# A change to a kernel

A Trainium2 kernel in Tile for eight cores. Each change is traced through the code before it is run; then its result is given, and at the end why.

## The inputs

From the reference program:

~~~python
D_MODEL = 1024
BATCH = 1
SEQ = 256
DEPTH = 2
CHUNK = 64
D_MIX = D_MODEL
N_SUB = 3
EPS = 1e-6
D_FF = ((8 * D_MODEL // 3 + 127) // 128) * 128
M_HEADS = 4
M_DQK = D_MODEL // 16
M_DV = D_MODEL // 8
M_WIDTH = M_HEADS * M_DV
GATE_CAP = 15.0
CONV_WIDTH = D_MODEL // 4
CONV_K = 3
A_HEADS = 4
A_KV_HEADS = 2
A_GROUP = A_HEADS // A_KV_HEADS
A_DH = D_MODEL // 16
A_WIDTH = A_HEADS * A_DH
WINDOW = 128
WIN_CHUNKS = WINDOW // CHUNK
N_BUCKETS = 32
MAX_DISTANCE = 128
SPLIT_SIZES = (M_HEADS * M_DQK, M_HEADS * M_DQK, M_WIDTH, M_HEADS, M_HEADS, M_WIDTH,
               CONV_WIDTH, CONV_WIDTH, CONV_WIDTH,
               A_HEADS * A_DH, A_KV_HEADS * A_DH, A_KV_HEADS * A_DH)
P_IN = sum(SPLIT_SIZES)
kernel_name = 'hybrid_mlstm_conv_swa_block'
_drawn_inputs = setup_float32
def setup_float32(seed: int = 0) -> dict:
    key = jax.random.key(0)
    ks = jax.random.split(key, 18)
    f32 = jnp.float32
    D = D_MODEL
    def nrm(k, shape, scale):
        return jax.random.normal(k, shape, f32) * scale
    return {
        'x': nrm(ks[0], (BATCH, SEQ, D), 1.0),
        'c': nrm(ks[1], (BATCH, D), 1.0),
        'ada_w': nrm(ks[2], (DEPTH, D, N_SUB * 3 * D), 0.5 * D ** -0.5),
        'ada_b': nrm(ks[3], (DEPTH, N_SUB * 3 * D), 0.01),
        'norm_pre': 1.0 + nrm(ks[4], (DEPTH, N_SUB, D), 0.05),
        'norm_post': 1.0 + nrm(ks[5], (DEPTH, N_SUB, D), 0.05),
        'ffn_w_gate': nrm(ks[6], (DEPTH, 2, D, D_FF), D ** -0.5),
        'ffn_w_up': nrm(ks[7], (DEPTH, 2, D, D_FF), D ** -0.5),
        'ffn_w_down': nrm(ks[8], (DEPTH, 2, D_FF, D), D_FF ** -0.5),
        'w_in': nrm(ks[9], (DEPTH, D, P_IN), D ** -0.5),
        'mlstm_igate_bias': nrm(ks[10], (DEPTH, M_HEADS), 0.1),
        'mlstm_fgate_bias': jnp.linspace(3.0, 6.0, M_HEADS, dtype=f32)[None, :]
                            + nrm(ks[11], (DEPTH, M_HEADS), 0.1),
        'mlstm_head_norm': 1.0 + nrm(ks[12], (DEPTH, M_WIDTH), 0.05),
        'conv_w': nrm(ks[13], (DEPTH, CONV_K, CONV_WIDTH), CONV_K ** -0.5),
        'attn_sinks': nrm(ks[14], (DEPTH, A_HEADS), 0.5),
        'rel_bias_table': nrm(ks[15], (N_BUCKETS, A_HEADS), 0.5),
        'w_out': nrm(ks[16], (DEPTH, D_MIX, D), D_MIX ** -0.5),
    }
def setup_float32(seed=0):
    import zlib
    import numpy as np
    out = dict(_drawn_inputs(seed))
    spreads = {}
    factors = {'mlstm_igate_bias': 64.0, 'attn_sinks': 8.0}
    for name, (base, spread) in spreads.items():
        noise = np.random.default_rng([zlib.crc32(name.encode()), seed]).standard_normal(out[name].shape)
        drawn = base * np.exp(spread * noise) if base else spread * noise
        out[name] = jnp.asarray(drawn.astype(out[name].dtype))
    for name, factor in factors.items():
        out[name] = (out[name] * factor).astype(out[name].dtype)
    return out
def setup_inputs():
    return {k: jnp.asarray(v).astype(jnp.bfloat16) for k, v in setup_float32(0).items()}
~~~

## The kernel

This version passes the check below. Lines that stand in the diff are not repeated here, as marked.

~~~python
import ml_dtypes
import numpy as np
import concourse.bass as bass
from concourse import mybir
BF = mybir.dt.bfloat16
F32 = mybir.dt.float32
I32 = mybir.dt.int32
A = mybir.AluOpType
AF = mybir.ActivationFunctionType
AX = mybir.AxisListType
RG = [list(range(8))]
EPS = 1e-6
NB = 2
T = 128
DFF = 2816
FS = DFF // 8
FBLK = [(0, 128), (128, 128), (256, 96)]
MAGIC = float(0x5F3759DF)
def input_shard_spec():
    c = ("core_a", "core_b", "hbm")
    return {
# ... lines 22 to 27 stand in the diff
    large = 8 + (np.log(np.maximum(n, 1) / 8) / np.log(128 / 8) * 8).astype(np.int32)
    large = np.minimum(large, 15)
    return (rel > 0).astype(np.int32) * 16 + np.where(n < 8, n, large)
def _consts():
    ident = np.eye(128, dtype=np.float32)
    s = np.arange(128)
    tri = np.where(s[:, None] > s[None, :], 1e30, 0.0).astype(np.float32)
    i = np.arange(128)[:, None]
    j = np.arange(256)[None, :]
    kc, qc = j // 64 - 2, i // 64
    amask = np.where((kc == qc) | (kc == qc - 1), 0.0, -1e30).astype(np.float32)
    rel = np.arange(384) - 255
    oh = (np.arange(32)[:, None] == _bucket(rel)[None, :]).astype(np.float32)
    return ident, tri, amask, oh
def kernel(tc, ins, outs):
    nc = tc.nc
    V, S, PE, SP, G = nc.vector, nc.scalar, nc.tensor, nc.sync, nc.gpsimd
    out = outs[0]
    pid = nc.partition_id()
    own = bass.ds(pid * 128, 128)
    from contextlib import ExitStack
    with ExitStack() as es:
        cst = es.enter_context(tc.sbuf_pool(name="cst", bufs=1))
        wk = es.enter_context(tc.sbuf_pool(name="wk", bufs=2))
        psp = es.enter_context(tc.psum_pool(name="psp", bufs=1))
        drp = nc.dram_tensor("bias_scratch", [2, 128, 384], BF)
        def bank(tag, bufs, dt=F32):
            return psp.tile([128, 512 if dt == F32 else 1024], dt, name="ps_" + tag, tag=tag, bufs=bufs)
        def pa():
            return bank("A", 3)
        def pb():
            return bank("B", 2)
        def py_():
            return bank("Y", 2)
        c_id, c_tri, c_am, c_oh = _consts()
        identf = cst.tile([128, 128], F32, name="identf")
        trim = cst.tile([128, 128], F32, name="trim")
        am = cst.tile([128, 256], F32, name="am")
# ... lines 66 to 95 stand in the diff
            wu.append(cst.tile([128, 8, FS], BF, name=f"wu{s}"))
# ... lines 97 to 115 stand in the diff
        sk = cst.tile([128, 2, 2], F32, name="sk")
        tb_ = cst.tile([32, 2], BF, name="tb_")
        h4 = pid % 4
        g2 = pid % 2
        for l in range(2):
            S.dma_start(out=gb_b[:, l, 0:1], in_=ins["mlstm_igate_bias"][l:l + 1, bass.ds(h4, 1)].to_broadcast([128, 1]))
# ... lines 122 to 137 stand in the diff
                    ld(128, 128, pid * 128 + (1800 - 512))
                    ld(256, 128, pid * 128 + (2056 - 512))
                with c2.Else():
                    ld(0, 128, pid * 128 + (2312 - 768))
# ... lines 142 to 222 stand in the diff
                inc = cc.remote_dma_broadcast_einops(dst, src, remote_sem=r, repeat="R p f -> S p R f")
                cc.wait_inc(r, inc, acquire=[dst])
        def alltoall(dst, src):
            with tc.collective(replica_groups=RG, shared_outs=[dst], sems=1) as cc:
# ... lines 227 to 311 stand in the diff
        Gc = [cst.tile([128, 256], F32, name=f"Gc{l}") for l in range(2)]
        Mx = [cst.tile([128, 256], F32, name=f"Mx{l}") for l in range(2)]
        acol = [cst.tile([128, 2], F32, name=f"acol{l}") for l in range(2)]
        uc = [cst.tile([128, 258], F32, name=f"uc{l}") for l in range(2)]
        akT = [cst.tile([128, 256], BF, name=f"akT{l}") for l in range(2)]
# ... lines 317 to 325 stand in the diff
            for h in range(2):
                p = pa()
                PE.matmul(p[:, 0:384], lhsT=tb_[:, h:h + 1].to_broadcast([32, 128]), rhs=ohb[:], start=True, stop=True)
                rb = wk.tile([128, 384], BF, name="rb")
                V.tensor_copy(rb[:], p[:, 0:384])
                S.dma_start(out=drp[h], in_=rb[:])
                bb = wk.tile([128, 256], BF, name="bb")
                src = bass.AP(drp, h * 128 * 384 + 127, [[383, 128], [1, 256]])
                S.dma_start(out=bb[:], in_=src)
                V.tensor_tensor(bias[:, h], bb[:], am[:], op=A.add)
        def make_wrep(l):
# ... lines 337 to 372 stand in the diff
            V.scalar_tensor_tensor(jk[:], ab[:], 1.0, identf[:], op0=A.mult, op1=A.mult, accum_out=acol[l][:, b:b + 1])
# ... lines 374 to 408 stand in the diff
            V.tensor_tensor(da[:], da[:], fl[:], op=A.max)
            V.scalar_tensor_tensor(da[:], da[:], EPS, da[:], op0=A.mult, op1=A.mult)
# ... lines 411 to 459 stand in the diff
                m = wk.tile([128, 4], F32, name="m")
                V.tensor_reduce(m[:, 0:1], ss[:, 0:nk], axis=AX.X, op=A.max)
                V.tensor_scalar(m[:, 1:2], m[:, 0:1], sk[:, l, h:h + 1], -1.0, op0=A.max, op1=A.mult)
                rr = wk.tile([128, 4], F32, name="rr")
                S.activation(ss[:, 0:nk], ss[:, 0:nk], AF.Exp, bias=m[:, 1:2], accum_out=rr[:, 0:1])
                S.activation(rr[:, 1:2], sk[:, l, h:h + 1], AF.Exp, bias=m[:, 1:2])
                V.tensor_tensor(rr[:, 2:3], rr[:, 0:1], rr[:, 1:2], op=A.add)
                V.reciprocal(rr[:, 3:4], rr[:, 2:3])
                pp = wk.tile([128, 256], BF, name="pp")
                V.tensor_scalar(pp[:, 0:nk], ss[:, 0:nk], rr[:, 3:4], None, op0=A.mult)
                pt = bank("T", 1, BF)
                for j in range(b + 1):
                    PE.transpose(pt[:, j * 128:j * 128 + 128], pp[:, j * 128:j * 128 + 128], ident[:])
                pT = wk.tile([128, 256], BF, name="pT")
                V.tensor_copy(pT[:, 0:nk], pt[:, 0:nk])
                for j in range(b + 1):
                    c0 = 64 if h == 0 else 0
                    PE.matmul(po[:, 0:128], lhsT=vz[l][:, j, c0:c0 + 128], rhs=pT[:, j * 128:j * 128 + 128], start=first, stop=h == 1 and j == b)
                    first = False
# ... lines 479 to 552 stand in the diff
~~~

## The check

Each version is built for the chip and then run in the instruction-level simulator with its race detector on. The run must end, and the outputs must be finite and agree with the reference within bounds. A version can fail by a data race, a semaphore race, a deadlock, NaN or inf, wrong values, a read of memory that it has not written, or a refusal by the build. The simulator fills memory that was never written with NaN and refuses most reads of bytes that still belong to an earlier tile. Tile gives a tile its slot at its first write; tiles of one tag take their slots in the order in which the code first writes them, while other ready work may be reordered; a deadlock over slots is found when the kernel is built.

## Change 1, to the kernel above

~~~diff
--- before.py
+++ after.py
@@ -22,6 +22,7 @@
         "ffn_w_gate": (None, None, None, c),
         "ffn_w_up": (None, None, None, c),
         "ffn_w_down": (None, None, c, None),
+        "w_out": (None, c, None),
     }
 def _bucket(rel):
     n = np.abs(rel)
@@ -66,30 +67,42 @@
         ohb = cst.tile([32, 384], BF, name="ohb")
         ident = cst.tile([128, 128], BF, name="ident")
         ones = cst.tile([128, 128], BF, name="ones")
-        sixt = cst.tile([128, 128], BF, name="sixt")
+        o1024 = cst.tile([128, 128], BF, name="o1024")
         o128 = cst.tile([128, 128], BF, name="o128")
-        scol = cst.tile([128, 4], BF, name="scol")
         onesf = cst.tile([128, 128], F32, name="onesf")
         zerof = cst.tile([128, 128], F32, name="zerof")
-        cT = cst.tile([128, 8], BF, name="cT")
+        kc = cst.tile([128, 2], F32, name="kc")
+        V.memset(kc[:, 0:1], EPS)
+        V.memset(kc[:, 1:2], 15.0)
+        chain = []
+        def load(out, in_):
+            d = SP.dma_start(out=out, in_=in_)
+            chain.append(d)
+            if len(chain) > 14:
+                tc.add_manual_dep(
+                    d.ins, chain[-3].ins.name,
+                    mybir.DependencyInfo(mybir.DependencyClass.Sync, mybir.DependencyReason.DATA),
+                    reason="pace",
+                )
         c8 = cst.tile([8, 128], BF, name="c8")
         S.dma_start(out=c8[:], in_=ins["c"].rearrange("a (k p) -> (a k) p", p=128))
-        S.dma_start(out=identf[:], in_=nc.inline_tensor(c_id, name="k_ident")[:, :])
-        vr = cst.tile([38, 128], BF, name="vr")
-        S.dma_start(out=vr[0:18], in_=ins["ada_b"].rearrange("l (j f) -> (l j) f", f=1024)[:, own])
-        S.dma_start(out=vr[18:24], in_=ins["norm_pre"].rearrange("l s f -> (l s) f")[:, own])
-        S.dma_start(out=vr[24:30], in_=ins["norm_post"].rearrange("l s f -> (l s) f")[:, own])
-        S.dma_start(out=vr[30:32], in_=ins["mlstm_head_norm"][:, bass.ds((pid % 4) * 128, 128)])
-        S.dma_start(out=vr[32:38], in_=ins["conv_w"].rearrange("l k f -> (l k) f")[:, bass.ds((pid % 2) * 128, 128)])
-        adw = [cst.tile([128, 8, 9, 128], BF, name=f"adw{l}") for l in range(2)]
-        def load_ada(l, j):
-            SP.dma_start(out=adw[l][:, :, j], in_=ins["ada_w"][l].rearrange("(k p) (j f) -> p k j f", p=128, f=1024)[:, :, j, own])
-        for j in range(3):
-            load_ada(0, j)
-        xo = cst.tile([128, 2, 128], BF, name="xo")
-        SP.dma_start(out=xo[:], in_=ins["x"][0].rearrange("(b p) f -> p b f", p=128)[:, :, own])
-        xfull = cst.tile([128, 2, 1024], BF, name="xfull")
-        SP.dma_start(out=xfull[:], in_=ins["x"][0].rearrange("(b p) f -> p b f", p=128))
+        S.dma_start(out=ident[:], in_=nc.inline_tensor(c_id.astype(ml_dtypes.bfloat16), name="k_ident")[:, :])
+        xs = cst.tile([32, 1024], BF, name="xs")
+        for b in range(NB):
+            S.dma_start(out=xs[b * 16:b * 16 + 16], in_=ins["x"][0, bass.ds(pid * 16 + b * 128, 16)])
+        vr0 = cst.tile([96, 128], BF, name="vr0")
+        vr1 = cst.tile([80, 128], BF, name="vr1")
+        vr2 = cst.tile([72, 128], BF, name="vr2")
+        S.dma_start(out=vr0[0:48], in_=ins["norm_pre"].rearrange("l s (k p) -> (l s k) p", p=128))
+        S.dma_start(out=vr0[48:96], in_=ins["norm_post"].rearrange("l s (k p) -> (l s k) p", p=128))
+        S.dma_start(out=vr1[0:72], in_=ins["ada_b"][0].rearrange("(k p) -> k p", p=128))
+        adw = [cst.tile([128, 3, 8, 384], BF, name=f"adw{l}") for l in range(2)]
+        def load_ada(l, i):
+            src = ins["ada_w"][l].rearrange("(k p) f -> p k f", p=128)
+            for hk in range(2):
+                k = slice(hk * 4, hk * 4 + 4)
+                load(adw[l][:, i, k], src[:, k, bass.ds(pid * 384 + i * 3072, 384)])
+        load_ada(0, 0)
         wg, wu, wd = [], [], []
         for s in range(4):
             wg.append(cst.tile([128, 8, FS], BF, name=f"wg{s}"))
@@ -97,19 +110,20 @@
             wd.append(cst.tile([128, 3, 1024], BF, name=f"wd{s}"))
         def load_ffn(s):
             l, i = divmod(s, 2)
-            SP.dma_start(out=wg[s][:], in_=ins["ffn_w_gate"][l, i].rearrange("(k p) f -> p k f", p=128))
-            SP.dma_start(out=wu[s][:], in_=ins["ffn_w_up"][l, i].rearrange("(k p) f -> p k f", p=128))
-            SP.dma_start(out=wd[s][:, 0:2], in_=ins["ffn_w_down"][l, i, 0:256].rearrange("(k p) f -> p k f", p=128))
-            SP.dma_start(out=wd[s][0:96, 2], in_=ins["ffn_w_down"][l, i, 256:352])
+            for w, n in ((wg, "ffn_w_gate"), (wu, "ffn_w_up")):
+                for hk in range(2):
+                    k = slice(hk * 4, hk * 4 + 4)
+                    load(w[s][:, k], ins[n][l, i].rearrange("(k p) f -> p k f", p=128)[:, k])
+            load(wd[s][:, 0:2], ins["ffn_w_down"][l, i, 0:256].rearrange("(k p) f -> p k f", p=128))
+            load(wd[s][0:96, 2], ins["ffn_w_down"][l, i, 256:352])
         load_ffn(0)
+        S.dma_start(out=vr1[72:74], in_=ins["mlstm_head_norm"][:, bass.ds((pid % 4) * 128, 128)])
+        S.dma_start(out=vr1[74:80], in_=ins["conv_w"].rearrange("l k f -> (l k) f")[:, bass.ds((pid % 2) * 128, 128)])
+        S.dma_start(out=vr2[:], in_=ins["ada_b"][1].rearrange("(k p) -> k p", p=128))
+        S.dma_start(out=identf[:], in_=nc.inline_tensor(c_id, name="k_identf")[:, :])
         S.dma_start(out=trim[:], in_=nc.inline_tensor(c_tri, name="k_tri")[:, :])
         S.dma_start(out=am[:], in_=nc.inline_tensor(c_am, name="k_am")[:, :])
         S.dma_start(out=ohb[:], in_=nc.inline_tensor(c_oh.astype(ml_dtypes.bfloat16), name="k_oh")[:, :])
-        for j in range(3, 9):
-            load_ada(0, j)
-        win = [cst.tile([128, 8, 384], BF, name=f"win{l}") for l in range(2)]
-        w8 = [cst.tile([128, 8, 8], BF, name=f"w8{l}") for l in range(2)]
-        wo = [cst.tile([128, 8, 128], BF, name=f"wo{l}") for l in range(2)]
         gb = cst.tile([128, 2, 2], F32, name="gb")
         gb_b = cst.tile([128, 2, 2], BF, name="gb_b")
         sk_b = cst.tile([128, 2, 2], BF, name="sk_b")
@@ -122,16 +136,19 @@
             S.dma_start(out=gb_b[:, l, 1:2], in_=ins["mlstm_fgate_bias"][l:l + 1, bass.ds(h4, 1)].to_broadcast([128, 1]))
             S.dma_start(out=sk_b[:, l], in_=ins["attn_sinks"][l:l + 1, bass.ds(g2 * 2, 2)].to_broadcast([128, 2]))
         S.dma_start(out=tb_[:], in_=ins["rel_bias_table"][:, bass.ds(g2 * 2, 2)])
+        win = [cst.tile([128, 8, 384], BF, name=f"win{l}") for l in range(2)]
+        w8 = [cst.tile([128, 8, 8], BF, name=f"w8{l}") for l in range(2)]
+        wo = [cst.tile([128, 1024], BF, name=f"wo{l}") for l in range(2)]
         def load_win(l):
             src = ins["w_in"][l].rearrange("(k p) f -> p k f", p=128)
             def ld(c0, n, off):
                 SP.dma_start(out=win[l][:, :, c0:c0 + n], in_=src[:, :, bass.ds(off, n)])
-            SP.dma_start(out=w8[l][:], in_=src[:, :, 1024:1032])
+            load(w8[l][:], src[:, :, 1024:1032])
             with tc.If(pid < 4) as c1:
                 ld(0, 64, pid * 64)
                 ld(64, 64, pid * 64 + 256)
-                ld(128, 128, pid * 128 + 512)
-                ld(256, 128, pid * 128 + 1032)
+                ld(128, 128, pid * 128 + 1032)
+                ld(256, 128, pid * 128 + 512)
             with c1.Else():
                 with tc.If(pid < 6) as c2:
                     ld(0, 128, pid * 128 + (1544 - 512))
@@ -142,81 +159,47 @@
                     ld(128, 64, pid * 64 + (2568 - 384))
                     ld(192, 64, pid * 64 + (2568 - 384))
                     ld(256, 64, pid * 64 + (2696 - 384))
-            SP.dma_start(out=wo[l][:], in_=ins["w_out"][l].rearrange("(k p) f -> p k f", p=128)[:, :, own])
+                    ld(320, 64, pid * 64 + (2696 - 384))
+            load(wo[l][:], ins["w_out"][l])
         load_win(0)
+        load_ada(0, 1)
+        load_ada(0, 2)
         load_ffn(1)
-        for j in range(9):
-            load_ada(1, j)
+        for i in range(3):
+            load_ada(1, i)
         load_ffn(2)
         load_win(1)
         load_ffn(3)
-        V.tensor_copy(ident[:], identf[:])
         V.memset(ones[:], 1.0)
-        V.memset(sixt[:], 1.0 / 16)
+        V.memset(o1024[:], 1.0 / 1024)
         V.memset(o128[:], 1.0 / 128)
         V.memset(onesf[:], 1.0)
         V.memset(zerof[:], 0.0)
-        V.memset(scol[:, 0:1], 1.0)
-        V.memset(scol[:, 1:2], 1.0)
-        V.memset(scol[:, 2:3], 2.0 / 16)
-        V.memset(scol[:, 3:4], 1.0 / 256)
+        def sigmoid(o, x, scale=-1.0):
+            S.activation(o, x, AF.Exp, scale=scale)
+            S.activation(o, o, AF.Ln, bias=1.0)
+            S.activation(o, o, AF.Exp, scale=-1.0)
+        cT = cst.tile([128, 8], BF, name="cT")
         pt = bank("T", 1, BF)
         PE.transpose(pt[:, 0:8], c8[:], ident[0:8, 0:8])
-        S.activation(cT[:], pt[:, 0:8], AF.Silu)
-        pt = bank("T", 1, BF)
-        PE.transpose(pt[:, 0:38], vr[:], ident[0:38, 0:38])
-        vc = cst.tile([128, 38], F32, name="vc")
-        V.tensor_copy(vc[:], pt[:, 0:38])
-        for l in range(2):
-            for i in (0, 2):
-                col = 24 + 3 * l + i
-                V.tensor_scalar(vc[:, col:col + 1], vc[:, col:col + 1], 0.5, None, op0=A.mult)
-        V.tensor_scalar(vc[:, 30:32], vc[:, 30:32], 0.5, None, op0=A.mult)
-        av = cst.tile([128, 6], F32, name="av")
-        bv = cst.tile([128, 6], F32, name="bv")
-        cv = cst.tile([128, 6], F32, name="cv")
-        def mods(s):
-            l, i = divmod(s, 3)
-            pm = py_()
-            for q in range(3):
-                j = 3 * i + q
-                for k in range(8):
-                    PE.matmul(pm[:, q:q + 1], lhsT=adw[l][:, k, j], rhs=cT[:, k:k + 1], start=k == 0, stop=k == 7)
-            mm = wk.tile([128, 3], F32, name="mm")
-            V.tensor_tensor(mm[:], pm[:, 0:3], vc[:, l * 9 + 3 * i:l * 9 + 3 * i + 3], op=A.add)
-            V.tensor_copy(bv[:, s:s + 1], mm[:, 0:1])
-            V.scalar_tensor_tensor(av[:, s:s + 1], mm[:, 1:2], 1.0, vc[:, 18 + s:19 + s], op0=A.add, op1=A.mult)
-            V.scalar_tensor_tensor(cv[:, s:s + 1], mm[:, 2:3], 1.0, vc[:, 24 + s:25 + s], op0=A.add, op1=A.mult)
-        def rsqrt16(v, nm):
-            i0 = wk.tile([128, 1], I32, name="rq_i" + nm)
-            y = wk.tile([128, 1], F32, name="rq_y" + nm)
-            w = wk.tile([128, 1], F32, name="rq_w" + nm)
-            y1 = wk.tile([128, 1], F32, name="rq_z" + nm)
-            w1 = wk.tile([128, 1], F32, name="rq_v" + nm)
-            y2 = wk.tile([128, 1], F32, name="rq_r" + nm)
-            V.tensor_single_scalar(i0[:], v[:].bitcast(I32), 1, op=A.arith_shift_right)
-            V.tensor_scalar(y[:].bitcast(I32), i0[:], -1.0, MAGIC, op0=A.mult, op1=A.add)
-            V.tensor_scalar(w[:], y[:], y[:], v[:], op0=A.mult, op1=A.mult)
-            V.scalar_tensor_tensor(y1[:], w[:], -3.0, y[:], op0=A.add, op1=A.mult)
-            V.tensor_scalar(w1[:], y1[:], y1[:], v[:], op0=A.mult, op1=A.mult)
-            V.scalar_tensor_tensor(y2[:], w1[:], -12.0, y1[:], op0=A.add, op1=A.mult)
-            return y2
-        xT = [cst.tile([128, 128], F32, name=f"xT{b}") for b in range(NB)]
-        sq0 = [cst.tile([128, 128], BF, name=f"sq0{b}") for b in range(NB)]
-        hsh = [None] * NB
-        def bcast(r, nm):
-            dg = wk.tile([128, 128], BF, name="dg" + nm)
-            V.tensor_scalar(dg[:], ident[:], r[:], None, op0=A.mult)
-            p = py_()
-            PE.matmul(p[:, 0:128], lhsT=sixt[:], rhs=dg[:], start=True, stop=True)
-            return p
-        def make_h(b, s, r2):
-            p = bcast(r2, "2")
-            u = wk.tile([128, 128], F32, name="hu")
-            V.tensor_tensor(u[:], xT[b][:], p[:, 0:128], op=A.mult)
-            hsh[b] = wk.tile([128, 128], BF, name=f"hsh{b}")
-            V.tensor_scalar(hsh[b][:], u[:], av[:, s:s + 1], bv[:, s:s + 1], op0=A.mult, op1=A.add)
-            S.activation(sq0[b][:], xT[b][:], AF.Square)
+        cf = wk.tile([128, 2, 8], F32, name="cf")
+        V.tensor_scalar(cf[:, 0], pt[:, 0:8], -80.0, None, op0=A.max)
+        sigmoid(cf[:, 1], cf[:, 0])
+        V.tensor_tensor(cT[:], pt[:, 0:8], cf[:, 1], op=A.mult)
+        vc0 = cst.tile([128, 96], F32, name="vc0")
+        vc1 = cst.tile([128, 80], F32, name="vc1")
+        vc2 = cst.tile([128, 72], F32, name="vc2")
+        def vtrans(vc, vr, n):
+            p = bank("T", 1, BF)
+            PE.transpose(p[:, 0:n], vr[0:n], ident[0:n, 0:n])
+            V.tensor_copy(vc[:, 0:n], p[:, 0:n])
+        vtrans(vc0, vr0, 96)
+        for q in (48, 64, 72, 88):
+            V.tensor_scalar(vc0[:, q:q + 8], vc0[:, q:q + 8], 0.5, None, op0=A.mult)
+        vtrans(vc1, vr1, 80)
+        av = cst.tile([128, 6, 8], F32, name="av")
+        bv = cst.tile([128, 6, 8], F32, name="bv")
+        cv = cst.tile([128, 6, 8], F32, name="cv")
         def gather(dst, src):
             with tc.collective(replica_groups=RG, shared_outs=[dst], sems=1) as cc:
                 (r,) = cc.sems
@@ -227,85 +210,104 @@
                 (r,) = cc.sems
                 inc = cc.remote_dma_broadcast_einops(dst, src, remote_sem=r, rearrange="R p S f -> S p R f")
                 cc.wait_inc(r, inc, acquire=[dst])
-        def tail(b, s, py):
-            c = cv[:, s:s + 1]
-            cy = wk.tile([128, 128], F32, name="cy")
-            V.tensor_scalar(cy[:], py[:, 0:128], c, None, op0=A.mult)
-            sq1 = wk.tile([128, 128], BF, name="sq1")
-            S.activation(sq1[:], py[:, 0:128], AF.Square)
-            pst = py_()
-            last = s == 5
-            PE.matmul(pst[:, 1:2], lhsT=sq1[:], rhs=scol[:, 1:2], start=True, stop=True)
-            if not last:
-                sq3 = wk.tile([128, 128], BF, name="sq3")
-                S.activation(sq3[:], py[:, 0:128], AF.Square, scale=c)
-                xc = wk.tile([128, 128], BF, name="xc")
-                V.tensor_tensor(xc[:], cy[:], xT[b][:], op=A.mult)
-                PE.matmul(pst[:, 0:1], lhsT=sq0[b][:], rhs=scol[:, 0:1], start=True, stop=True)
-                PE.matmul(pst[:, 3:4], lhsT=sq3[:], rhs=scol[:, 3:4], start=True, stop=True)
-                PE.matmul(pst[:, 2:3], lhsT=xc[:], rhs=scol[:, 2:3], start=True, stop=True)
-            n = 4
-            st = wk.tile([128, n], F32, name="st")
-            if last:
-                V.memset(st[:], 0.0)
-                V.tensor_copy(st[:, 1:2], pst[:, 1:2])
-            else:
-                V.tensor_copy(st[:], pst[:, 0:n])
-            sts = wk.tile([128, 8, n], F32, name=f"sts{b}")
-            gather(sts[:], st[:])
-            red = wk.tile([128, n], F32, name="red")
-            V.tensor_reduce(red[:], sts[:].rearrange("p r f -> p f r"), axis=AX.X, op=A.add)
-            v1 = wk.tile([128, 1], F32, name="v1")
-            V.tensor_scalar(v1[:], red[:, 1:2], 1.0 / 1024, EPS, op0=A.mult, op1=A.add)
-            r1 = rsqrt16(v1, "a")
-            p1 = bcast(r1, "1")
-            tt = wk.tile([128, 128], F32, name="tt")
-            V.tensor_tensor(tt[:], cy[:], p1[:, 0:128], op=A.mult)
+        def mods(subs):
+            n = len(subs)
+            pm = py_()
+            for x, s in enumerate(subs):
+                l, i = divmod(s, 3)
+                for q in range(3):
+                    col = x * 3 + q
+                    for k in range(8):
+                        PE.matmul(pm[:, col:col + 1], lhsT=adw[l][:, i, k, q * 128:q * 128 + 128], rhs=cT[:, k:k + 1], start=k == 0, stop=k == 7)
+            ms = wk.tile([128, 3 * n], F32, name=f"ms{subs[0]}", bufs=1)
+            V.tensor_copy(ms[:], pm[:, 0:3 * n])
+            mg = cst.tile([128, 8, 3 * n], F32, name=f"mg{subs[0]}")
+            gather(mg[:], ms[:])
+            for x, s in enumerate(subs):
+                l, i = divmod(s, 3)
+                vb = (vc1, vc2)[l]
+                mm = wk.tile([128, 8, 3], F32, name="mm")
+                V.tensor_tensor(mm[:], mg[:, :, x * 3:x * 3 + 3], vb[:, 24 * i:24 * i + 24].rearrange("p (r f) -> p r f", f=3), op=A.add)
+                m = mm[:].rearrange("p r f -> p (r f)")
+                V.tensor_copy(bv[:, s], m[:, 0:8])
+                V.scalar_tensor_tensor(av[:, s], m[:, 8:16], 1.0, vc0[:, 8 * s:8 * s + 8], op0=A.add, op1=A.mult)
+                V.scalar_tensor_tensor(cv[:, s], m[:, 16:24], 1.0, vc0[:, 48 + 8 * s:56 + 8 * s], op0=A.add, op1=A.mult)
+        xT = [cst.tile([128, 8, 16], F32, name=f"xT{b}") for b in range(NB)]
+        hsh = [None] * NB
+        def bk(v):
+            return v.unsqueeze(2).to_broadcast([128, 8, 16])
+        def tk(v):
+            return v.unsqueeze(1).to_broadcast([128, 8, 16])
+        def rms(src, nm):
+            sq = wk.tile([128, 8, 16], BF, name="sq" + nm)
+            S.activation(sq[:], src, AF.Square)
+            p = py_()
+            for k in range(8):
+                PE.matmul(p[:, 0:16], lhsT=o1024[:], rhs=sq[:, k], start=k == 0, stop=k == 7)
+            r = wk.tile([128, 16], F32, name="rs" + nm)
+            S.activation(r[:], p[:, 0:16], AF.Ln, bias=kc[:, 0:1])
+            S.activation(r[:], r[:], AF.Exp, scale=-0.5)
+            return r
+        def make_h(b, s):
+            xa = wk.tile([128, 8, 16], F32, name="xa")
+            r = rms(xT[b][:], "b")
+            V.tensor_tensor(xa[:], xT[b][:], bk(av[:, s]), op=A.mult)
+            u = wk.tile([128, 8, 16], F32, name="hu")
+            V.tensor_tensor(u[:], xa[:], tk(r[:]), op=A.mult)
+            hsh[b] = wk.tile([128, 8, 16], BF, name=f"hsh{b}")
+            V.tensor_tensor(hsh[b][:], u[:], bk(bv[:, s]), op=A.add)
+        ysrc = [None] * NB
+        def P2(b, s):
+            yr = wk.tile([128, 8, 128], BF, name=f"yr{b}", tag=f"rx{b}")
+            alltoall(yr[:], ysrc[b][:])
+            py = py_()
+            for r in range(8):
+                PE.matmul(py[:, 0:128], lhsT=ident[:], rhs=yr[:, r], start=r == 0, stop=r == 7)
+            pyv = py[:, 0:128].rearrange("p (k t) -> p k t", k=8)
+            r1 = rms(pyv, "a")
+            cy = wk.tile([128, 8, 16], F32, name="cy")
+            V.tensor_tensor(cy[:], pyv, bk(cv[:, s]), op=A.mult)
+            tt = wk.tile([128, 8, 16], F32, name="tt")
+            V.tensor_tensor(tt[:], cy[:], tk(r1[:]), op=A.mult)
             V.tensor_tensor(xT[b][:], xT[b][:], tt[:], op=A.add)
-            if last:
-                return
-            t1 = wk.tile([128, 1], F32, name="t1")
-            V.tensor_scalar(t1[:], red[:, 3:4], r1[:], red[:, 2:3], op0=A.mult, op1=A.add)
-            t2 = wk.tile([128, 1], F32, name="t2")
-            V.tensor_scalar(t2[:], t1[:], r1[:], red[:, 0:1], op0=A.mult, op1=A.add)
-            v2 = wk.tile([128, 1], F32, name="v2")
-            V.tensor_scalar(v2[:], t2[:], 1.0 / 1024, EPS, op0=A.mult, op1=A.add)
-            r2 = rsqrt16(v2, "b")
-            make_h(b, s + 1, r2)
-        ysrc = [None] * NB
-        mix = [None] * NB
+            if s < 5:
+                make_h(b, s + 1)
+        def down(b, blocks, w):
+            ys = wk.tile([128, 8, 8, 16], BF, name=f"ys{b}", bufs=1)
+            ps = [pb(), pb()]
+            nk = len(blocks)
+            for k, (wt, rhs) in enumerate(blocks):
+                for hb in range(2):
+                    for jj in range(4):
+                        fb = hb * 4 + jj
+                        PE.matmul(ps[hb][:, jj * 128:jj * 128 + 128], lhsT=wt(fb), rhs=rhs, start=k == 0 and jj == 0, stop=k == nk - 1, skip_group_check=True)
+            for hb in range(2):
+                dst = ys[:, :, hb * 4:hb * 4 + 4, :].rearrange("p s j i -> p j s i")
+                src = ps[hb][:].rearrange("p (j s i) -> p j s i", j=4, s=8)
+                if hb == 0:
+                    S.copy(dst, src)
+                else:
+                    V.tensor_copy(dst, src)
+            ysrc[b] = ys[:].rearrange("p s j i -> p s (j i)")
+        def hblk(hT, k):
+            return hT[:, :, k * 16:k * 16 + 16]
         def ffn1(b, s, f):
             hT = wk.tile([128, 8, 128], BF, name=f"hT{b}", tag=f"rx{b}")
-            gather(hT[:], hsh[b][:])
+            gather(hT[:], hsh[b][:].rearrange("p k t -> p (k t)"))
             act = wk.tile([128, 3, 128], BF, name="act")
             for j, (o, n) in enumerate(FBLK):
                 p = pa()
                 for q, w in enumerate((wg[f], wu[f])):
                     for k in range(8):
-                        PE.matmul(p[0:n, q * 128:q * 128 + 128], lhsT=w[:, k, o:o + n], rhs=hT[:, k], start=k == 0, stop=k == 7)
-                sl = wk.tile([128, 128], BF, name="sl")
-                S.activation(sl[0:n], p[0:n, 0:128], AF.Silu)
-                V.tensor_tensor(act[0:n, j], sl[0:n], p[0:n, 128:256], op=A.mult)
-            ys = wk.tile([128, 8, 128], BF, name=f"ys{b}", bufs=1)
-            for hb in range(2):
-                p = pb()
-                for jj in range(4):
-                    fb = hb * 4 + jj
-                    for k, (o, n) in enumerate(FBLK):
-                        PE.matmul(p[:, jj * 128:jj * 128 + 128], lhsT=wd[f][0:n, k, fb * 128:fb * 128 + 128], rhs=act[0:n, k], start=k == 0, stop=k == 2)
-                dst = ys[:, hb * 4:hb * 4 + 4].rearrange("p a f -> p (a f)")
-                if hb == 0:
-                    S.copy(dst, p[:])
-                else:
-                    V.tensor_copy(dst, p[:])
-            ysrc[b] = ys
-        def ffn2(b, s):
-            yr = wk.tile([128, 8, 128], BF, name=f"yr{b}", tag=f"rx{b}")
-            alltoall(yr[:], ysrc[b][:])
-            py = py_()
-            for r in range(8):
-                PE.matmul(py[:, 0:128], lhsT=ident[:], rhs=yr[:, r], start=r == 0, stop=r == 7)
-            tail(b, s, py)
+                        PE.matmul(p[0:n, q * 128:q * 128 + 128], lhsT=w[:, k, o:o + n], rhs=hblk(hT, k), start=k == 0, stop=k == 7)
+                gc = wk.tile([128, 128], F32, name="gc")
+                V.tensor_scalar(gc[0:n], p[0:n, 0:128], -80.0, None, op0=A.max)
+                sg = wk.tile([128, 128], F32, name="sg")
+                sigmoid(sg[0:n], gc[0:n])
+                gu = wk.tile([128, 128], F32, name="gu")
+                V.tensor_tensor(gu[0:n], gc[0:n], p[0:n, 128:256], op=A.mult)
+                V.tensor_tensor(act[0:n, j], gu[0:n], sg[0:n], op=A.mult)
+            down(b, [((lambda fb, k=k, n=n: wd[f][0:n, k, fb * 128:fb * 128 + 128]), act[0:n, k]) for k, (o, n) in enumerate(FBLK)], None)
         wrep = [cst.tile([128, 2, 8, 128], BF, name=f"wrep{l}") for l in range(2)]
         kT = [cst.tile([64, 256], BF, name=f"kT{l}") for l in range(2)]
         vv = [cst.tile([128, 2, 128], BF, name=f"vv{l}") for l in range(2)]
@@ -317,9 +319,8 @@
         vz = [cst.tile([128, 2, 192], BF, name=f"vz{l}") for l in range(2)]
         bias = cst.tile([128, 2, 256], F32, name="bias")
         def mixer_setup():
-            V.tensor_scalar(gb[:], gb_b[:], 1.0 / 15, None, op0=A.mult)
+            V.tensor_copy(gb[:], gb_b[:])
             V.tensor_copy(sk[:], sk_b[:])
-            vh = V.partition_id() % 4
             for l in range(2):
                 G.memset(uc[l][:, 0:2], 0.0)
                 G.memset(vz[l][:], 0.0)
@@ -337,36 +338,34 @@
             for q in range(2):
                 for k in range(8):
                     V.tensor_copy(wrep[l][:, q, k], w8[l][:, k, bass.ds(h4 + 4 * q, 1)].to_broadcast([128, 128]))
-        def proj(p, lo, n, w, c0, hT):
-            for k in range(8):
-                PE.matmul(p[0:n, lo:lo + 128], lhsT=w[:, k, c0:c0 + n], rhs=hT[:, k], start=k == 0, stop=k == 7)
-        def projT(p, lo, n, w, c0, hT):
-            for k in range(8):
-                PE.matmul(p[:, lo:lo + n], lhsT=hT[:, k], rhs=w[:, k, c0:c0 + n], start=k == 0, stop=k == 7)
-        def mlstm(b, l, hT, mx):
+        def proj(b, l, hT):
             w = win[l]
-            tb = slice(b * 128, b * 128 + 128)
             pg = pa()
             for q in range(2):
                 for k in range(8):
-                    PE.matmul(pg[:, q * 128:q * 128 + 128], lhsT=wrep[l][:, q, k], rhs=hT[:, k], start=k == 0, stop=k == 7)
+                    PE.matmul(pg[:, q * 128:q * 128 + 128], lhsT=wrep[l][:, q, k], rhs=hblk(hT, k), start=k == 0, stop=k == 7)
+            p12 = pa()
+            for q in range(2):
+                for k in range(8):
+                    PE.matmul(p12[:, q * 128:q * 128 + 128], lhsT=w[:, k, q * 128:q * 128 + 128], rhs=hblk(hT, k), start=k == 0, stop=k == 7)
+            p3 = pa()
+            for k in range(8):
+                PE.matmul(p3[:, 0:128], lhsT=w[:, k, 256:384], rhs=hblk(hT, k), start=k == 0, stop=k == 7)
+            return pg, p12, p3
+        def mlstm(b, l, pg, p12, p3, mx):
+            tb = slice(b * 128, b * 128 + 128)
             th = wk.tile([128, 2, 128], F32, name="th")
-            for q in (1, 0):
-                S.activation(th[:, q], pg[:, q * 128:q * 128 + 128], AF.Tanh, scale=1.0 / 15, bias=gb[:, l, q:q + 1])
-            po = pa()
-            proj(po, 0, 128, w, 256, hT)
-            to = wk.tile([128, 128], F32, name="to")
-            S.activation(to[:], po[:, 0:128], AF.Tanh, scale=0.5)
-            gs = wk.tile([128, 128], F32, name="gs")
-            V.tensor_scalar(gs[:], to[:], 1.0, vc[:, 30 + l:31 + l], op0=A.add, op1=A.mult)
-            ee = wk.tile([128, 128], F32, name="ee")
-            S.activation(ee[:], th[:, 1], AF.Exp, scale=-15.0)
+            for q in range(2):
+                V.tensor_scalar(th[:, q], pg[:, q * 128:q * 128 + 128], gb[:, l, q:q + 1], -600.0, op0=A.add, op1=A.max)
+            sigmoid(th[:], th[:], scale=-2.0 / 15)
             sp = wk.tile([128, 128], F32, name="spl")
-            S.activation(sp[:], ee[:], AF.Ln, bias=1.0)
+            S.activation(sp[:], th[:, 1], AF.Exp, scale=-30.0, bias=kc[:, 1:2])
+            S.activation(sp[:], sp[:], AF.Ln, bias=1.0)
+            V.tensor_scalar(th[:, 0], th[:, 0], 30.0, -15.0, op0=A.mult, op1=A.add)
             gi = 0.0 if b == 0 else Gc[l][:, 127:128]
             V.tensor_tensor_scan(Gc[l][:, tb], onesf[:], sp[:], gi, op0=A.mult, op1=A.add)
             ab = wk.tile([128, 128], F32, name="ab")
-            V.scalar_tensor_tensor(ab[:], th[:, 0], 15.0, Gc[l][:, tb], op0=A.mult, op1=A.add)
+            V.tensor_tensor(ab[:], th[:, 0], Gc[l][:, tb], op=A.add)
             mi = -1e30 if b == 0 else Mx[l][:, 127:128]
             V.tensor_tensor_scan(Mx[l][:, tb], zerof[:], ab[:], mi, op0=A.add, op1=A.max)
             jk = wk.tile([128, 128], F32, name="jk")
@@ -374,35 +373,37 @@
             mt = wk.tile([128, 128], F32, name="mt")
             V.tensor_tensor(mt[:], Mx[l][:, tb], trim[:], op=A.add)
             D = wk.tile([128, 2, 128], F32, name="D")
-            S.activation(D[:, b], mt[:], AF.Exp, scale=-1.0, bias=acol[l][:, b:b + 1])
             if b == 1:
                 S.activation(D[:, 0], Mx[l][:, tb], AF.Exp, scale=-1.0, bias=acol[l][:, 0:1])
+            S.activation(D[:, b], mt[:], AF.Exp, scale=-1.0, bias=acol[l][:, b:b + 1])
             fl = wk.tile([128, 128], F32, name="fl")
             V.tensor_tensor(fl[:], Gc[l][:, tb], Mx[l][:, tb], op=A.subtract)
             S.activation(fl[:], fl[:], AF.Exp)
-            pq = pa()
-            proj(pq, 0, 64, w, 0, hT)
-            proj(pq, 128, 64, w, 64, hT)
             qT = wk.tile([64, 128], BF, name="qT")
-            V.tensor_copy(qT[:], pq[0:64, 0:128])
-            V.tensor_copy(kT[l][:, tb], pq[0:64, 128:256])
-            pv = pa()
-            projT(pv, 0, 128, w, 128, hT)
-            V.tensor_copy(vv[l][:, b], pv[:, 0:128])
+            V.tensor_copy(qT[:], p12[0:64, 0:128])
+            V.tensor_copy(kT[l][:, tb], p12[64:128, 0:128])
+            vf = wk.tile([128, 128], BF, name="vf")
+            V.tensor_copy(vf[:], p3[:, 0:128])
+            vt = bank("T", 1, BF)
+            PE.transpose(vt[:, 0:128], vf[:], ident[:])
+            V.tensor_copy(vv[l][:, b], vt[:, 0:128])
+            gs = wk.tile([128, 128], F32, name="gs")
+            V.tensor_scalar(gs[:], p12[:, 128:256], -80.0, None, op0=A.max)
+            sigmoid(gs[:], gs[:])
+            V.tensor_scalar(gs[:], gs[:], vc1[:, 72 + l:73 + l], None, op0=A.mult)
             P = wk.tile([128, 2, 128], BF, name="P")
+            pc = pb()
             for j in range(b + 1):
-                pc = pa()
-                PE.matmul(pc[:, 0:128], lhsT=kT[l][:, j * 128:j * 128 + 128], rhs=qT[:], start=True, stop=True)
-                V.scalar_tensor_tensor(P[:, j], pc[:, 0:128], 0.125, D[:, j], op0=A.mult, op1=A.mult)
-            pn = pa()
-            pd = pa()
+                PE.matmul(pc[:, j * 128:j * 128 + 128], lhsT=kT[l][:, j * 128:j * 128 + 128], rhs=qT[:], start=True, stop=True)
+                V.scalar_tensor_tensor(P[:, j], pc[:, j * 128:j * 128 + 128], 0.125, D[:, j], op0=A.mult, op1=A.mult)
+            pq = pb()
+            pn, pd, pm = pq[:, 0:128], pq[:, 128:256], pq[:, 256:384]
             for j in range(b + 1):
                 PE.matmul(pn[:, 0:128], lhsT=vv[l][:, j], rhs=P[:, j], start=j == 0, stop=j == b)
             for j in range(b + 1):
                 PE.matmul(pd[:, 0:128], lhsT=ones[:], rhs=P[:, j], start=j == 0, stop=j == b)
             sn = wk.tile([128, 128], BF, name="sn")
             S.activation(sn[:], pn[:, 0:128], AF.Square)
-            pm = pa()
             PE.matmul(pm[:, 0:128], lhsT=o128[:], rhs=sn[:], start=True, stop=True)
             da = wk.tile([128, 128], F32, name="da")
             S.activation(da[:], pd[:, 0:128], AF.Abs)
@@ -411,49 +412,39 @@
             V.tensor_tensor(da[:], da[:], pm[:, 0:128], op=A.add)
             S.activation(da[:], da[:], AF.Ln)
             S.activation(da[:], da[:], AF.Exp, scale=-0.5)
-            o1 = wk.tile([128, 128], F32, name="o1")
-            V.tensor_tensor(o1[:], pn[:, 0:128], da[:], op=A.mult)
-            V.tensor_tensor(mx[:], o1[:], gs[:], op=A.mult)
-        def conv(b, l, hT, mx):
-            w = win[l]
+            V.tensor_tensor(gs[:], pn[:, 0:128], gs[:], op=A.mult)
+            V.tensor_tensor(mx[:], da[:], gs[:], op=A.mult)
+        def conv(b, l, pg, p12, p3, mx):
             o = 2 + b * 128
-            pc = pa()
-            proj(pc, 0, 128, w, 256, hT)
-            px = pa()
-            proj(px, 0, 128, w, 128, hT)
-            xs = wk.tile([128, 128], F32, name="xs")
-            S.copy(xs[:], pc[:, 0:128])
+            x_ = wk.tile([128, 128], F32, name="xsc")
+            S.copy(x_[:], p3[:, 0:128])
             u = uc[l]
-            V.tensor_tensor(u[:, o:o + 128], px[:, 0:128], xs[:], op=A.mult)
-            pbb = pa()
-            proj(pbb, 0, 128, w, 0, hT)
-            cw = 32 + 3 * l
+            V.tensor_tensor(u[:, o:o + 128], p12[:, 128:256], x_[:], op=A.mult)
+            cw = 74 + 3 * l
             y = wk.tile([128, 128], F32, name="yc")
-            V.tensor_scalar(y[:], u[:, o:o + 128], vc[:, cw + 2:cw + 3], None, op0=A.mult)
-            V.scalar_tensor_tensor(y[:], u[:, o - 1:o + 127], vc[:, cw + 1:cw + 2], y[:], op0=A.mult, op1=A.add)
-            V.scalar_tensor_tensor(y[:], u[:, o - 2:o + 126], vc[:, cw:cw + 1], y[:], op0=A.mult, op1=A.add)
-            V.tensor_tensor(mx[:], pbb[:, 0:128], y[:], op=A.mult)
-        def attn(b, l, hT, mx):
-            w = win[l]
+            V.tensor_scalar(y[:], u[:, o:o + 128], vc1[:, cw + 2:cw + 3], None, op0=A.mult)
+            V.scalar_tensor_tensor(y[:], u[:, o - 1:o + 127], vc1[:, cw + 1:cw + 2], y[:], op0=A.mult, op1=A.add)
+            V.scalar_tensor_tensor(y[:], u[:, o - 2:o + 126], vc1[:, cw:cw + 1], y[:], op0=A.mult, op1=A.add)
+            V.tensor_tensor(mx[:], p12[:, 0:128], y[:], op=A.mult)
+        def attn(b, l, pg, p12, p3, mx):
             tb = slice(b * 128, b * 128 + 128)
-            pq = pa()
-            proj(pq, 0, 128, w, 0, hT)
             qz = wk.tile([128, 2, 128], BF, name="qz")
             V.memset(qz[:], 0.0)
-            V.tensor_copy(qz[0:64, 0], pq[0:64, 0:128])
-            V.tensor_copy(qz[64:128, 1], pq[64:128, 0:128])
-            pk = pa()
-            proj(pk, 0, 128, w, 128, hT)
-            S.copy(akT[l][:, tb], pk[:, 0:128])
-            pv = pa()
-            projT(pv, 0, 64, w, 256, hT)
-            S.copy(vz[l][:, b, 64:128], pv[:, 0:64])
+            V.tensor_copy(qz[0:64, 0], p12[0:64, 0:128])
+            V.tensor_copy(qz[64:128, 1], p12[64:128, 0:128])
+            S.copy(akT[l][:, tb], p12[:, 128:256])
+            vf = wk.tile([128, 128], BF, name="vf")
+            V.tensor_copy(vf[:], p3[:, 0:128])
+            vt = bank("T", 1, BF)
+            PE.transpose(vt[:, 0:128], vf[:], ident[:])
+            S.copy(vz[l][:, b, 64:128], vt[:, 0:64])
             nk = 128 * (b + 1)
             j0 = 256 - nk
             po = pb()
+            pcs = pb()
             first = True
             for h in range(2):
-                pc = pa()
+                pc = pcs[:, h * 256:h * 256 + 256]
                 PE.matmul(pc[:, 0:nk], lhsT=qz[:, h], rhs=akT[l][:, 0:nk], start=True, stop=True)
                 ss = wk.tile([128, 256], F32, name="ss")
                 V.scalar_tensor_tensor(ss[:, 0:nk], pc[:, 0:nk], 0.125, bias[:, h, j0:256], op0=A.mult, op1=A.add)
@@ -479,74 +470,55 @@
             V.tensor_copy(mx[:], po[:, 0:128])
         def mix1(b, s, l):
             hT = wk.tile([128, 8, 128], BF, name=f"hT{b}", tag=f"rx{b}")
-            gather(hT[:], hsh[b][:])
+            gather(hT[:], hsh[b][:].rearrange("p k t -> p (k t)"))
+            ps = proj(b, l, hT)
             mx = wk.tile([128, 128], BF, name=f"mx{b}")
             with tc.If(pid < 4) as c1:
-                mlstm(b, l, hT, mx)
+                mlstm(b, l, *ps, mx)
             with c1.Else():
                 with tc.If(pid < 6) as c2:
-                    conv(b, l, hT, mx)
+                    conv(b, l, *ps, mx)
                 with c2.Else():
-                    attn(b, l, hT, mx)
-            mix[b] = mx
-        def mix2(b, s, l):
-            mT = wk.tile([128, 8, 128], BF, name=f"mT{b}", tag=f"rx{b}")
-            gather(mT[:], mix[b][:])
-            py = py_()
-            for k in range(8):
-                PE.matmul(py[:, 0:128], lhsT=wo[l][:, k], rhs=mT[:, k], start=k == 0, stop=k == 7)
-            tail(b, s, py)
-        mods(0)
+                    attn(b, l, *ps, mx)
+            down(b, [((lambda fb: wo[l][:, fb * 128:fb * 128 + 128]), mx[:])], None)
+        mods([0])
+        px = bank("T", 1, BF)
+        for k in range(8):
+            PE.transpose(px[:, k * 32:k * 32 + 32], xs[:, k * 128:k * 128 + 128], ident[0:32, 0:32])
         for b in range(NB):
-            pt = bank("T", 1, BF)
-            PE.transpose(pt[:, 0:128], xo[:, b], ident[:])
-            V.tensor_copy(xT[b][:], pt[:, 0:128])
-            jk = wk.tile([128, 1024], BF, name="jkx", bufs=1)
-            sx = wk.tile([128, 1], F32, name="sx")
-            S.activation(jk[:], xfull[:, b], AF.Square, accum_out=sx[:])
-            v = wk.tile([128, 1], F32, name="v2")
-            V.tensor_scalar(v[:], sx[:], 1.0 / 1024, EPS, op0=A.mult, op1=A.add)
-            make_h(b, 0, rsqrt16(v, "b"))
+            V.tensor_copy(xT[b][:], px[:, 0:256].rearrange("p (k b t) -> p k b t", k=8, b=2)[:, :, b])
+            make_h(b, 0)
         def P1(b, s):
             l, i = divmod(s, 3)
             if i == 1:
                 mix1(b, s, l)
             else:
                 ffn1(b, s, 2 * l + i // 2)
-        def P2(b, s):
-            l, i = divmod(s, 3)
-            if i == 1:
-                mix2(b, s, l)
-            else:
-                ffn2(b, s)
         P1(0, 0)
-        mods(1)
+        vtrans(vc2, vr2, 72)
         for s in range(6):
             if s > 0:
                 P2(1, s - 1)
             P1(1, s)
             if s == 0:
+                mods([1, 2])
                 mixer_setup()
                 make_wrep(0)
-            if s == 1:
-                mods(2)
             if s == 2:
                 make_wrep(1)
-                mods(3)
-            if s == 3:
-                mods(4)
-                mods(5)
+                mods([3, 4, 5])
             P2(0, s)
             if s < 5:
                 P1(0, s + 1)
         P2(1, 5)
         for b in range(NB):
-            xb = wk.tile([128, 128], BF, name="xb")
+            xb = wk.tile([128, 8, 16], BF, name="xb")
             V.tensor_copy(xb[:], xT[b][:])
             pt = bank("T", 1, BF)
-            PE.transpose(pt[:, 0:128], xb[:], ident[:])
-            xt = wk.tile([128, 128], BF, name="xt")
-            V.tensor_copy(xt[:], pt[:, 0:128])
-            og = wk.tile([128, 8, 128], BF, name=f"og{b}", tag=f"rx{b}")
-            gather(og[:], xt[:])
-            SP.dma_start(out=out[0, b * 128:b * 128 + 128].rearrange("p (r f) -> p r f", r=8), in_=og[:])
+            for k in range(8):
+                PE.transpose(pt[0:16, k * 128:k * 128 + 128], xb[:, k], ident[:])
+            xt = wk.tile([16, 1024], BF, name="xt")
+            V.tensor_copy(xt[:], pt[0:16, 0:1024])
+            og = adw[b][0:16].rearrange("p a k f -> p (a k f)")[:, 0:8192].rearrange("p (r f) -> p r f", r=8)
+            gather(og, xt[:])
+            SP.dma_start(out=out[0, b * 128:b * 128 + 128].rearrange("(r i) f -> i r f", i=16), in_=og)
~~~

### Trace

1. Hunks in order.
 - `w_out` becomes sharded on its row axis.
 - Constants: `sixt`, `scol`, `vr`, `xo`, `xfull` go; `o1024`, `kc`, `xs`, `vr0/1/2` come. `adw` is reshaped to `[128,3,8,384]`, and `load` adds a pacing edge.
 - FFN loads are split in halves. `win` columns 128 to 383 are re-ordered, and `wo` is `[128,1024]`.
 - `Silu` and `Tanh` are replaced by `sigmoid`. `mods` computes 384 columns per core and gathers.
 - `xT` and `hsh` become `[128,8,16]`: 16 tokens per core per block. `tail` becomes `P2`, with an all-to-all and a local `rms`.
 - `down` is shared by FFN and mixer. `proj` runs on all cores, outside the branch.
 - The mixers read `pg`, `p12`, `p3`; tag B serves mLSTM and attention scores. The output gather lands in a view of `adw[b]`.

2. Pacing. `load` appends, then ties `d` to `chain[-3]`, two loads back. Counts: `load_ada(0,0)` 2, FFN 0 reaches 8, `w8` 9, `wo` 10, two ada loads reach 14, so the first edge is load 15 on load 13. Could this be circular? Every edge joins a later load to an earlier one, and the destinations are bufs=1 tiles of their own with no slot to wait for. With the later load as the waiter, as the call is written, no cycle exists.

3. Modulation indexing. Core r loads columns `pid*384 + i*3072`; matmul `q` gives column r*384+q*128+p, which is block 3r+q. `mg[:, :, x*3:x*3+3]` flattened as `(r f)` gives 24 blocks: 0-7 shift, 8-15 scale, 16-23 gate, matching `m[:,0:8]`, `m[:,8:16]`, `m[:,16:24]`. Bias rows `24*i` come from `vr1[0:72]` (9216/128 = 72). The halved columns 48, 64, 72, 88 are s = 0, 2, 3, 5, the old set. `vr1` rows 0:72, 72:74 and 74:80 are all written before `vtrans(vc1, vr1, 80)`. Values agree.

4. Are `av[:, s]` and `cv[:, s]` written before use? `mods([0])` precedes the first `make_h`. `mods([1,2])` precedes `P2(0,0)`, which calls `make_h(0,1)`. At s=2, `mods([3,4,5])` precedes `P2(0,2)`, and `vc2` is filled after `P1(0,0)`. Each write is traced ahead of its read.

5. Input transposes. `xs` has 32 rows; eight transposes write `px[:, k*32:k*32+32]`, so columns 0 to 255 are full. The view `(k b t)` with b=2 leaves t=16. Unit-step 32-element runs avoid the paired-slot hazard of 2-byte transposes that the Trainium skill's PSUM page describes. `ident` is now loaded directly by DMA, and `identf` is still loaded for `acol`.

6. `rms`: eight matmuls with 1/1024 accumulate into `p[:, 0:16]`, so every partition holds the mean for 16 tokens; then Ln with bias `kc[:,0:1]`=EPS and Exp with -0.5. Square reads `pyv` in PSUM, which ScalarE may do. The VectorE products `cy` and `tt` each have at most one PSUM input.

7. Gathered layout. `hT[p, r, k*16+t]`; `hblk` takes `[128,8,16]`, 128 moving columns in token order r*16+t. It is used only as `rhs`, against a 128-column output; the element counts agree. A shape check stricter than that is not printed.

8. `down`: is one start per bank sound? For k=0, jj=0, start clears the bank's bits. jj=1,2,3 without start find clear bits and overwrite; k=1,2 accumulate on set bits. The Trainium skill's PSUM page names this as a working idiom with disjoint columns, given that the starting matmul issues first; the code writes it first and all four share the same `rhs`. M is 128, so all quadrants are covered. K=96 in the last FFN block reads only `wd[0:96]` and `act[0:96]`, both written.

9. `ys` is `[p,s,j,i]` and the source view is `(j s i)`; the destination permuted to `p j s i` matches. The all-to-all sends slice s to core s; `yr[:, r]` summed by `ident` gives `(k t)`, the layout of `xT`. For the mixer, core pid's rows of `w_out` are pid*128 onward: heads 0-3, conv 4-5, attention 6-7. This fits 512+256+256.

10. Projection columns. mLSTM: q 0:64, k 64:128, output gate at 1032, v at 512. `p12[0:64]` is q, `p12[64:128]` is k, the second half is the gate, `p3` is v, transposed into `vv`. The `kT` copy moves PSUM partitions 64-127 to SBUF 0-63, aligned on quadrants, with a single input. Conv: B, second and third pieces stay at 0, 128, 256. Attention: the new `ld(320, 64, ...)` fills the columns that `p3` now reads.

11. Gates. tanh(x/15) is 2σ(2x/15)-1, so 15tanh is 30σ-15. `scale=-30.0` with bias 15 gives exp(-15tanh), and Ln of 1 plus that is the old softplus. `gb` is no longer divided by 15, consistent with the -2/15 scale. The clamp -600 caps the exponent at 80; -80 does the same elsewhere: e^80 is finite in fp32. The head norm is no longer halved, as σ replaces 1+tanh.

12. Banks: A 3, B 2, Y 2, T 1, eight in all. `proj` takes exactly three A. mLSTM takes B for `pc` and `pq`, released before `down` takes two; attention takes `pcs` and `po`. Could `pd`'s start clear bits between `pn` j=0 and j=1 in `pq`? That needs PE matmuls of one bank to swap. They are written pn, pn, pd, pd, and Tile gives same-bank TensorE pairs queue order. Within `pc`, the j=1 write against the VectorE read of j=0 is a same-tensor same-bank pair of two engines, which Tile serializes. In `P2`, py and rms's p fill Y; the next p needs only py's last reader `cy`. No slot cycle appears.

13. Output. `pt[0:16, k*128:...]` fills 1024 bf16, one bank. `og` flattens 3*8*384 = 9216 and takes 8192; row r*16+i receives core r's token i, matching `(r i) f -> i r f`. `adw[0]` was last read by `mods([1,2])`, `adw[1]` by `mods([3,4,5])`, tracked on the tile; the collective names the view in `shared_outs`. How its peers' readiness is signalled is not printed.

14. Space: `adw` keeps 18432 bytes each, `wo` 2048 each, while `xfull` and `xo` go. New tiles are of the same order; no sum is needed.

15. Weighing. No traced value, slot or index disagrees. The riskiest new access is the remote write into `adw[b]`, closed by `gather(og, xt[:])` declaring it through `shared_outs=[dst]` and `acquire=[dst]`. Residual doubt lies in the shared-bank groups of `pq` and in the builder's view of 3-D moving operands. The forecast is a pass.

Verdict before the run: it passes the check (chance of passing: 77 in 100).

### Result

The version passed the check.

## Why change 1 passed

A near version deadlocked:

~~~text
concourse.bass_interp.DeadlockException: Deadlock detected!
Tile ps_A_856 (needed by I-857, InstMatmult from kernel.py::397) is waiting for a slot of tag 'A' of pool 'psp' (bufs=3); all of that tag's slots are held by ps_A_773, ps_A_790, ps_A_807.
If the tiles on a line above must be live at the same time, raise bufs= for their tag or give some of them another tag.
Core 0, ins I-858, InstTensorScalarPtr from kernel.py::398 deadlocked waiting for instruction I-857, InstMatmult from kernel.py::397 to complete in instruction I-858
Core 0, ins I-861, InstMatmult from kernel.py::402 deadlocked waiting for instruction I-858, InstTensorScalarPtr from kernel.py::398 to complete in instruction I-861
[cut]
~~~

From that version to this one:

~~~diff
--- before.py
+++ after.py
@@ -393,10 +393,10 @@
             V.tensor_scalar(gs[:], gs[:], vc1[:, 72 + l:73 + l], None, op0=A.mult)
             P = wk.tile([128, 2, 128], BF, name="P")
+            pc = pb()
             for j in range(b + 1):
-                pc = pa()
-                PE.matmul(pc[:, 0:128], lhsT=kT[l][:, j * 128:j * 128 + 128], rhs=qT[:], start=True, stop=True)
-                V.scalar_tensor_tensor(P[:, j], pc[:, 0:128], 0.125, D[:, j], op0=A.mult, op1=A.mult)
-            pn = pa()
-            pd = pa()
+                PE.matmul(pc[:, j * 128:j * 128 + 128], lhsT=kT[l][:, j * 128:j * 128 + 128], rhs=qT[:], start=True, stop=True)
+                V.scalar_tensor_tensor(P[:, j], pc[:, j * 128:j * 128 + 128], 0.125, D[:, j], op0=A.mult, op1=A.mult)
+            pq = pb()
+            pn, pd, pm = pq[:, 0:128], pq[:, 128:256], pq[:, 256:384]
             for j in range(b + 1):
                 PE.matmul(pn[:, 0:128], lhsT=vv[l][:, j], rhs=P[:, j], start=j == 0, stop=j == b)
@@ -405,5 +405,4 @@
             sn = wk.tile([128, 128], BF, name="sn")
             S.activation(sn[:], pn[:, 0:128], AF.Square)
-            pm = pa()
             PE.matmul(pm[:, 0:128], lhsT=o128[:], rhs=sn[:], start=True, stop=True)
             da = wk.tile([128, 128], F32, name="da")
@@ -443,7 +442,8 @@
             j0 = 256 - nk
             po = pb()
+            pcs = pb()
             first = True
             for h in range(2):
-                pc = pa()
+                pc = pcs[:, h * 256:h * 256 + 256]
                 PE.matmul(pc[:, 0:nk], lhsT=qz[:, h], rhs=akT[l][:, 0:nk], start=True, stop=True)
                 ss = wk.tile([128, 256], F32, name="ss")
~~~

The easiest place to break was tag A. `bank("A", 3)` gives three slots, and `proj` now takes all three before the branch: `pg`, `p12` and `p3`, which the mixers read later. A fourth A tile first written inside an arm, while those three are still held, has no slot.

`pc = pb()` with `pq = pb()` and `pn, pd, pm = pq[:, 0:128], pq[:, 128:256], pq[:, 256:384]` in `mlstm`, and `pcs = pb()` in `attn`, keep it right. The scores and sums use tag B, whose two slots `mlstm` and `attn` each fill with two tiles; `conv` takes none.

The near version wrote `pc = pa()` inside `mlstm`. Its message says `ps_A_856`, needed by a matmul, waits for tag 'A' with `bufs=3`, held by `ps_A_773`, `ps_A_790`, `ps_A_807`. Those three fit `pg`, `p12`, `p3`: their numbers lie 17 apart, as a tile and the 16 matmuls that fill it would be. By the line numbers of the diff, line 397 is the matmul into `pc`, and I-858, the `InstTensorScalarPtr` of line 398 that waits on it, is the `P[:, j]` multiply.

By that line `mlstm` has made its last read of all three. Likely the slots could not come free inside the arm because they were allocated outside it and an `If` is scheduled as one unit; the message shows only that they were held. The passing kernel before the change allocated its mixers' A tiles inside the arms.

On a chip. No chip run of this version is shown, and a pass in the simulator leaves that open.

The trace in hindsight. The forecast was right. Step 12 decided it: three A tiles in `proj`, with two B tiles in `mlstm` (`pc`, `pq`) and two in `attn` (`pcs`, `po`), agree with the code. It did not ask why a fourth A tile inside an arm would fail. Its eight-bank sum, 3+2+2+1, recounts correctly.

Step 5 speaks only of the input transposes and holds for them; the output transposes, which it leaves out, have runs 128 long, even too.

The result settles, for the checker, the doubts about the groups sharing `pq`, the 3-D moving operands and the gather into `adw[b]`. Step 13 left peer readiness as unseen. Step 2's edge direction rested on how the call reads.

To carry over. When PSUM tiles are allocated before a conditional block and read inside its arms, count the tag's slots with those tiles held, and check that each further tile in the arm has a slot in some tag.
